# A change to a kernel

A Trainium2 kernel in raw Bass for eight cores. Each change is traced through the code before it is run; then its result is given, and at the end why.

## The inputs

From the reference program:

~~~python
D_MODEL = 1024
BATCH = 8
SEQ = 2048
DEPTH = 1
CTX_LEN = 256
GRID_W = 64
FOURIER_GROUPS = 4
FOURIER_GROUP_DIM = 128
FOURIER_WIDTH = FOURIER_GROUPS * FOURIER_GROUP_DIM
MLA_HEADS = 8
QK_NOPE_DIM = 64
QK_ROPE_DIM = 32
V_HEAD_DIM = 64
Q_LORA_RANK = 256
KV_LORA_RANK = 128
MIX_WIDTH = FOURIER_WIDTH + MLA_HEADS * V_HEAD_DIM
KV_COL = FOURIER_WIDTH + Q_LORA_RANK
IN_WIDTH = FOURIER_WIDTH + Q_LORA_RANK + KV_LORA_RANK + QK_ROPE_DIM
D_FF = -(-8 * D_MODEL // (3 * 256)) * 256
ROPE_BASE = 10000.0
NORM_EPS = 1e-6
Q_BLOCK = 128
def setup_inputs(seed: int = 0) -> dict:
    key = jax.random.key(seed)
    ks = jax.random.split(key, 20)
    f32 = jnp.float32
    def w(k, shape, fan_in):
        return jax.random.normal(k, shape, f32) * fan_in ** -0.5
    def gain(k, shape):
        return 1.0 + 0.1 * jax.random.normal(k, shape, f32)
    return {
        "x": jax.random.normal(ks[0], (BATCH, SEQ, D_MODEL), f32),
        "c": jax.random.normal(ks[1], (BATCH, D_MODEL), f32),
        "ctx": jax.random.normal(ks[2], (BATCH, CTX_LEN, D_MODEL), f32),
        "c_ctx": jax.random.normal(ks[3], (D_MODEL,), f32),
        "w_ada": w(ks[4], (DEPTH, D_MODEL, 6 * D_MODEL), D_MODEL),
        "b_ada": 0.02 * jax.random.normal(ks[5], (DEPTH, 6 * D_MODEL), f32),
        "g_pre_mix": gain(ks[6], (DEPTH, D_MODEL)),
        "g_post_mix": gain(ks[7], (DEPTH, D_MODEL)),
        "g_pre_ffn": gain(ks[8], (DEPTH, D_MODEL)),
        "g_post_ffn": gain(ks[9], (DEPTH, D_MODEL)),
        "w_in": w(ks[10], (DEPTH, D_MODEL, IN_WIDTH), D_MODEL),
        "g_q_a": gain(ks[11], (DEPTH, Q_LORA_RANK)),
        "w_q_b": w(ks[12], (DEPTH, Q_LORA_RANK, MLA_HEADS * (QK_NOPE_DIM + QK_ROPE_DIM)), Q_LORA_RANK),
        "g_kv_a": gain(ks[13], (DEPTH, KV_LORA_RANK)),
        "w_kv_b": w(ks[14], (DEPTH, KV_LORA_RANK, MLA_HEADS * (QK_NOPE_DIM + V_HEAD_DIM)), KV_LORA_RANK),
        "w_fourier": w(ks[15], (DEPTH, FOURIER_GROUPS, FOURIER_GROUP_DIM, FOURIER_GROUP_DIM), FOURIER_GROUP_DIM),
        "w_out": w(ks[16], (DEPTH, MIX_WIDTH, D_MODEL), MIX_WIDTH),
        "w_gate": w(ks[17], (DEPTH, D_MODEL, D_FF), D_MODEL),
        "w_up": w(ks[18], (DEPTH, D_MODEL, D_FF), D_MODEL),
        "w_down": w(ks[19], (DEPTH, D_FF, D_MODEL), D_FF),
    }
~~~

## The kernel

This version passes the check below. Parts that the changes do not touch are left out, as marked.

~~~python
from contextlib import ExitStack
import numpy as np
import ml_dtypes
import concourse.bass as bass
import concourse.mybir as mybir
from concourse.bass_utils import run_bass_kernel_spmd
F32 = mybir.dt.float32
BF16 = mybir.dt.bfloat16
AF = mybir.ActivationFunctionType
ALU = mybir.AluOpType
S = 2048
C = 256
D = 1024
NK = S + C
# ... lines 15 to 17 left out
SCALE = 96.0 ** -0.5
KB = 1024
# ... lines 20 to 28 left out
BLOCKS = [(hf, fb) for hf in range(2) for fb in range(6)]
def cols(fb):
    return 512 if fb < 5 else 256
# ... lines 32 to 39 stand in the diff
        q.append(("F", n))
        q += [("L", k + 2) for k in range(10) if last[k] == n]
        if n % 2 == 1:
            if t - 1 <= 15:
                q += [("X", t - 1), ("S", t - 1)]
# ... lines 45 to 51 stand in the diff
    q += [("Z", t) for t in range(8)]
    for n in range(44, 88):
        q.append(("F", n))
# ... lines 55 to 63 left out
def front():
    def queries(p):
        return [("br", p, gr, v) for gr in range(2) for v in range(2)] + [("bq", p, pr) for pr in range(4)]
# ... lines 67 to 77 stand in the diff
        for b, main in enumerate([("q", p, 0), ("q", p, 1), ("kv", p), ("kr", p), ("u", p, 0), ("u", p, 1), ("u", p, 2), ("u", p, 3)]):
            ev.append(main)
            if b == 0:
                ev += [("S", nt // 2), ("X", nt + 2)]
            if b == 1:
                ev += [("X", nt + 3), ("R", nt // 2 + 1)]
            if b == 3:
                ev += [("nq", p), ("S", nt // 2 + 1)]
            if b == 4:
                ev += [("Nq", p), ("nk", p)]
            if b == 5:
                ev.append(("Nk", p))
            if 2 <= b <= 5 and nt + b - 2 < TILE0[p + 2]:
                ev.append(("t", nt + b - 2))
            if b == 6:
                ev.append(("X", nt + 4))
            if b == 7:
                ev += [("X", nt + 5), ("R", nt // 2 + 2)]
# ... lines 96 to 101 left out
    ev += [("kv", 3), ("S", 8)] + todo[:2] + [("t", 14), ("kr", 3)] + todo[2:4] + [("t", 15), ("nk", 3)] + todo[4:6] + [("t", 16)] + todo[6:8]
    ev += [("Nk", 3), ("t", 17)] + todo[8:]
    todo = keys(3)
    ev += [("q", 4, 0)] + todo[:2] + [("q", 4, 1)] + todo[2:4] + [("kv", 4)] + todo[4:] + [("kr", 4), ("nq", 4), ("u", 4, 0), ("Nq", 4), ("nk", 4)]
    todo = keys(4) + queries(4)
    ev += [("u", 4, 1), ("Nk", 4), ("u", 4, 2)] + todo[:2] + [("u", 4, 3)] + todo[2:]
# ... lines 108 to 118 stand in the diff
        return nc.dram_tensor(name, list(shape), dt, kind="ExternalInput").ap()
    x_d = din("x", [S, D])
    ctx_d = din("ctx", [C, D])
# ... lines 122 to 129 left out
    win_d = din("w_in", [D, 960])
    wqb_d = din("w_q_b", [256, 1024])
    wkv_d = din("w_kv", [128, 1024])
    wf_d = din("w_f", [128, 512])
    wout_d = din("w_out", [D, D])
# ... lines 135 to 157 left out
    win = T("win", [128, 8, 960], BF16, R1 + 20 * KB)
# ... lines 159 to 171 left out
    wp = T("wp", [128, 8, 960], BF16, R6)
    wqb = T("wqb", [128, 2, 1024], BF16, R6 + 15 * KB)
    wkv = T("wkv", [128, 1024], BF16, R6 + 20 * KB)
# ... lines 175 to 194 left out
    p8x, p8o = p7x[0:2], p7x[2:4]
# ... lines 196 to 204 left out
    wout = T("wout", [128, 8, 1024], BF16, R6)
    PT = [T("PT%d" % i, [128, 1024], BF16, R7 + i * 2 * KB) for i in range(3)]
    G1 = T("G1", [128, 1024], F32, R8)
    G2 = T("G2", [128, 1024], F32, R8 + 4 * KB)
    o = R8 + 8 * KB
    wf = T("wf", [128, 4, 128], BF16, o); o += 1024
# ... lines 211 to 218 left out
    Acol = T("Acol", [128, 3, 8], F32, o); o += 96
    gqc = T("gqc", [128, 2], F32, o); o += 32
    gkvc = T("gkvc", [128, 1], F32, o); o += 32
# ... lines 222 to 225 left out
    rstd2 = T("rstd2", [128, 4], F32, o); o += 32
# ... lines 227 to 234 left out
    def pb(b, n=512, p0=0, p1=128):
        return psum[p0:p1, b, 0:n]
# ... lines 237 to 239 left out
        return psum[:, b:b + n, :].rearrange("p a b -> p (a b)").bitcast(BF16).rearrange("p (k t) -> p k t", k=8)
    tpx = [tpv(0, 1), tpv(1, 1)]
    tp7 = tpv(4, 2)
# ... lines 243 to 253 stand in the diff
            before["kv", g] = ("kv", g - 1)
    for g, old in ((1, 0), (2, 1), (4, 2)):
        before["q", g, 0], before["q", g, 1] = ("q", old, 0), ("q", old, 1)
# ... lines 257 to 268 left out
    def ntok(g):
        return C if g == CTX else 512
# ... lines 271 to 273 left out
        g = block_of(i)
        j = i - TILE0[g]
        return xT[g % 2][:, :, j * 128:(j + 1) * 128]
# ... lines 277 to 284 stand in the diff
    l_gate = [sem("l_gate%d" % i) for i in range(2)]
    l_tab, l_alt = sem("l_tab"), sem("l_alt")
    l_p7x = [sem("l_p7x%d" % i) for i in range(4)]
    l_x1 = [sem("l_x1_%d" % i) for i in range(2)]
    l_wg = [sem("l_wg%d" % i) for i in range(2)]
    l_p8x = [sem("l_p8x%d" % i) for i in range(2)]
# ... lines 291 to 297 stand in the diff
    p_kv, a_kvsq, p_kvn, a_kvln, a_kvrs, v_kvn = [sem(n) for n in ("p_kv", "a_kvsq", "p_kvn", "a_kvln", "a_kvrs", "v_kvn")]
    p_kr, v_kr, g_kr = [sem(n) for n in ("p_kr", "v_kr", "g_kr")]
    p_br, v_br, g_rq, p_bq, a_bq, v_bq = [sem(n) for n in ("p_br", "v_br", "g_rq", "p_bq", "a_bq", "v_bq")]
    p_bk, a_bk, v_bk, p_bv, a_bv, v_bv, g_vones = [sem(n) for n in ("p_bk", "a_bk", "v_bk", "p_bv", "a_bv", "v_bv", "g_vones")]
    p_s, a_exp, p_pv, v_den, v_cat = [sem(n) for n in ("p_s", "a_exp", "p_pv", "v_den", "v_cat")]
    v_eo, v_fold, v_end, v_prow, p_ch, v_pq, p_ea, v_ea, p_eb, v_four, p_wfo, v_wfo = [
        sem(n) for n in ("v_eo", "v_fold", "v_end", "v_prow", "p_ch", "v_pq", "p_ea", "v_ea", "p_eb", "v_four", "p_wfo", "v_wfo")]
    p_y, v_yc, v_ysq, a_ysq, g_yms, g_yrs, v_yt, g_x1, v_x1sq, a_x1sq, g_x1ms, g_x1rs, v_x1s, p_tp7, a_h2, v_h2 = [
        sem(n) for n in ("p_y", "v_yc", "v_ysq", "a_ysq", "g_yms", "g_yrs", "v_yt", "g_x1", "v_x1sq", "a_x1sq", "g_x1ms", "g_x1rs", "v_x1s", "p_tp7", "a_h2", "v_h2")]
    p_g, p_up, a_sg, v_act = [sem(n) for n in ("p_g", "p_up", "a_sg", "v_act")]
    p_z, a_zsq, g_zms, g_zrs, v_zt, g_zo, v_zo = [sem(n) for n in ("p_z", "a_zsq", "g_zms", "g_zrs", "v_zt", "g_zo", "v_zo")]
    def pe(e):
        def ada_cols(i, w, nns, b=7):
            cv = psum[:, b, 0:16].rearrange("p (n r) -> p n r", r=2)
            for nn in nns:
                for kc in range(8):
                    m = e.matmul(cv[:, nn, :], lhsT=w[:, kc, nn * 128:(nn + 1) * 128], rhs=sil_bf[:, kc, :], start=kc == 0, stop=kc == 7)
            if nn == 7:
                m.then_inc(p_ada, 1)
        def bias():
            for ch in range(8):
                c0 = ch * 128 if ch < 7 else 832
                for kc in range(8):
                    m = e.matmul(psum[:, bank["C", 0], 16 + ch * 2:18 + ch * 2], lhsT=win[:, kc, c0:c0 + 128], rhs=shb[:, kc, :], start=kc == 0, stop=kc == 7)
            m.then_inc(p_bias, 1)
        def freed(key):
            if key not in before:
                return
            old = before[key]
# ... lines 327 to 334 stand in the diff
                e.wait_ge(a_kvln, g + 1)
            elif kind == "q":
                e.wait_ge(v_qn, 2 * LAT[g] + old[2] + 1)
            elif kind == "kv":
                e.wait_ge(v_kvn, g + 1)
            elif kind == "kr":
                e.wait_ge(v_kr, g + 1)
            elif kind == "u":
                e.wait_ge(v_u if old[2] % 2 else a_u, 2 * LAT[g] + old[2] // 2 + 1)
            elif kind == "br":
                e.wait_ge(v_br, 4 * LAT[g] + 2 * old[2] + old[3] + 1)
            elif kind == "bq":
                e.wait_ge(a_bq, 4 * LAT[g] + old[2] + 1)
                e.wait_ge(v_bq, 4 * LAT[g] + old[2] + 1)
            elif kind == "bk":
                e.wait_ge(a_bk, 4 * g + old[2] + 1)
                e.wait_ge(v_bk, 4 * g + old[2] + 1)
            elif kind == "bv":
                e.wait_ge(v_bv if old[2] % 2 else a_bv, VEVEN[g] + old[2] // 2 + 1)
        def project(key, c0, done):
            g = key[1]
            b, t = bank[key], ntok(g)
            w, c0 = (wpc, c0 - 768) if g == CTX else (wp, c0)
            freed(key)
# ... lines 359 to 364 stand in the diff
        for ev in FRONT_PE:
            kind = ev[0]
            if kind == "t":
                i = ev[1]
# ... lines 369 to 374 stand in the diff
            elif kind == "A":
                e.wait_ge(c_sil, 1)
                e.wait_ge(l_sc, 16)
                ada_cols(0, wsc, range(8), bank[ev])
            elif kind == "C":
                e.wait_ge(l_sh, 16)
                freed(ev)
                ada_cols(1, wsh, range(8), bank[ev])
                e.wait_ge(v_shb, 1)
# ... lines 384 to 389 left out
            elif kind == "kv":
                if ev[1] == CTX:
                    e.wait_ge(a_t, 7)
                    e.wait_ge(v_t, 7)
                    e.wait_ge(g_wpc, 8)
                project(ev, 768, p_kv)
            elif kind == "kr":
# ... lines 397 to 399 left out
            elif kind == "nq":
# ... lines 401 to 404 left out
                for c in range(2):
                    m = e.matmul(pb(bank[ev]), lhsT=ones_bf[:], rhs=sq[:, c, :], start=c == 0, stop=c == 1)
                m.then_inc(p_qn, 1)
            elif kind == "nk":
# ... lines 409 to 411 left out
                e.matmul(pb(bank[ev], ntok(g)), lhsT=ones_bf[:], rhs=sk[:, 0:ntok(g)], start=True, stop=True).then_inc(p_kvn, 1)
            elif kind == "br":
# ... lines 414 to 420 stand in the diff
                m.then_inc(p_br, 1)
            elif kind == "bq":
                e.wait_ge(v_qn, 2 * LAT[ev[1]] + 2)
                freed(ev)
                for rc in range(2):
                    m = e.matmul(pb(bank[ev]), lhsT=wqb[:, rc, ev[2] * 128:(ev[2] + 1) * 128], rhs=qn[:, rc, :], start=rc == 0, stop=rc == 1)
                m.then_inc(p_bq, 1)
# ... lines 428 to 434 stand in the diff
                freed(ev)
                e.matmul(pb(bank[ev]), lhsT=kvn[:, ev[2] * 128:(ev[2] + 1) * 128], rhs=wkv[:, 512:1024], start=True, stop=True).then_inc(p_bv, 1)
        def scores(i):
            h, tq = UNITS[i // 9]
            sb = (i % 2) * 2
            if i == 0:
# ... lines 441 to 444 left out
                e.wait_ge(l_kr, 64)
            if i == 1:
                e.wait_ge(v_qn, 8)
            if i == 6:
                e.wait_ge(a_bk, 20)
                e.wait_ge(v_bk, 20)
                e.wait_ge(l_kr, 80)
            if i % 72 == 0:
                e.wait_ge(a_bq, 4 * (tq + 1))
                e.wait_ge(v_bq, 4 * (tq + 1))
                e.wait_ge(l_rq, 64 * (tq + 1))
# ... lines 456 to 461 left out
        def channels(ci):
# ... lines 463 to 469 left out
            for g in range(4):
                if ci < 16:
                    if ci == 0 and g == 0:
                        e.wait_ge(l_csc, 16)
# ... lines 474 to 510 left out
        def fold_wf(i):
            g, nh = i // 2, i % 2
# ... lines 513 to 519 left out
        def ada_between(i):
# ... lines 521 to 526 left out
            for n, at in GATE_AT.items():
                if at <= i < at + 8:
                    nh = (i - at) // 4
# ... lines 530 to 539 left out
        def y_between(i):
            for t, at in Y_AT.items():
                if at <= i < at + 8:
                    nh, c0 = (i - at) // 4, 2 * ((i - at) % 4)
# ... lines 544 to 594 left out
        for kind, n in SEQ:
# ... lines 596 to 634 left out
            elif kind == "Z":
# ... lines 636 to 640 left out
                if n >= 2:
                    e.wait_ge(v_zt, n - 1)
# ... lines 643 to 648 left out
    def act(e):
# ... lines 650 to 654 left out
        e.wait_ge(l_cvec, 16)
        e.activation(out=sil_bf[:], in_=csil[:], func=AF.Silu).then_inc(c_sil, 1)
        e.wait_ge(c_ones, 1)
        for ev in FRONT:
# ... lines 659 to 678 left out
            elif kind == "q":
                g, c = LAT[ev[1]], ev[2]
                e.wait_ge(p_q, 2 * g + c + 1)
                if g == 0:
                    e.wait_ge(v_bias, 1)
                elif c == 0:
                    e.wait_ge(v_qn, 2 * g)
                e.activation(out=sq[:, c, :], in_=pb(bank[ev]), func=AF.Square, bias=biasc[:, 4 + c, 0:1]).then_inc(a_qsq, 1)
            elif kind == "nq":
                g = LAT[ev[1]]
                e.wait_ge(p_qn, g + 1)
                e.activation(out=rbq[:], in_=pb(bank[ev]), func=AF.Ln, scale=1.0 / 256, bias=epst[:]).then_inc(a_qln, 1)
                e.wait_ge(a_qln, g + 1)
                e.activation(out=rbq[:], in_=rbq[:], func=AF.Exp, scale=-0.5).then_inc(a_qrs, 1)
            elif kind == "kv":
# ... lines 694 to 698 left out
                e.activation(out=sk[:, 0:t], in_=pb(bank[ev], t), func=AF.Square, bias=biasc[:, 6, r:r + 1]).then_inc(a_kvsq, 1)
            elif kind == "nk":
                g, t = ev[1], ntok(ev[1])
                e.wait_ge(p_kvn, g + 1)
                e.activation(out=rbk[:, 0:t], in_=pb(bank[ev], t), func=AF.Ln, scale=1.0 / 128, bias=epst[:]).then_inc(a_kvln, 1)
                e.wait_ge(a_kvln, g + 1)
                e.activation(out=rbk[:, 0:t], in_=rbk[:, 0:t], func=AF.Exp, scale=-0.5).then_inc(a_kvrs, 1)
            elif kind == "u" and ev[2] % 2 == 0:
                g, c = LAT[ev[1]], ev[2]
                e.wait_ge(p_u, 4 * g + c + 1)
                e.activation(out=UT[:, c, g * 512:(g + 1) * 512], in_=pb(bank[ev]), func=AF.Identity, bias=biasc[:, c, 0:1]).then_inc(a_u, 1)
            elif kind == "bq":
                g, pr = LAT[ev[1]], ev[2]
                e.wait_ge(p_bq, 4 * g + pr + 1)
                e.activation(out=QTl[g][0:64, 2 * pr, :], in_=pb(bank[ev], 512, 0, 64), func=AF.Copy).then_inc(a_bq, 1)
            elif kind == "bk":
                g, pr = ev[1:]
                e.wait_ge(p_bk, 4 * g + pr + 1)
                e.activation(out=kdst(g, 2 * pr + 1), in_=pb(bank[ev], ntok(g), 64, 128), func=AF.Copy).then_inc(a_bk, 1)
            elif kind == "bv" and ev[2] % 2 == 0:
                g, j = ev[1:]
                e.wait_ge(p_bv, TILE0[g] + j + 1)
                e.activation(out=Vt[:, vtile(g, j), :, 0:64], in_=pb(bank[ev]).rearrange("p (h d) -> p h d", h=8), func=AF.Copy).then_inc(a_bv, 1)
        done = {"y": 0, "X": 0}
        def ynorm(t):
# ... lines 724 to 727 left out
            if done["X"]:
                e.wait_ge(a_x1sq, done["X"])
# ... lines 730 to 734 left out
        def xnorm(t):
# ... lines 736 to 738 left out
            if done["X"]:
                e.wait_ge(a_x1sq, done["X"])
            e.wait_ge(g_x1rs, t - 3)
            done["X"] += 1
            e.activation(out=junk7[:], in_=p7x[c][:], func=AF.Square, scale=1.0 / 32, accum_out=ssq[:, c:c + 1]).then_inc(a_x1sq, 1)
        for i in range(NIT):
            e.wait_ge(p_s, i + 1)
            if i >= 3:
# ... lines 747 to 753 stand in the diff
            elif kind == "T" and n % 2:
                e.wait_ge(p_tp7, n + 1)
                for kc in range(4):
                    e.activation(out=h2T[:, kc, (n - 1) * 128:(n + 1) * 128], in_=tp7[:, kc, :], func=AF.Identity,
                                 scale=Acol[:, 2, kc:kc + 1], bias=modc[:, 3, kc, 0:1]).then_inc(a_h2, 1)
            elif kind == "F":
# ... lines 760 to 763 left out
            elif kind == "Z":
                q = (n % 2) * 2
                for nh in range(2):
                    e.wait_ge(p_z, 2 * n + nh + 1)
                    if n == 0 and nh == 0:
                        e.wait_ge(a_ysq, 10)
                        e.wait_ge(a_x1sq, 10)
                    if n or nh:
                        e.wait_ge(a_zsq, 2 * n + nh)
                    if n >= 2 and nh == 0:
                        e.wait_ge(g_zms, n - 1)
                    e.activation(out=junk7[:, 0:512], in_=pb(q + nh), func=AF.Square, scale=1.0 / 32, accum_out=ssq2[:, q + nh:q + nh + 1]).then_inc(a_zsq, 1)
    def dve(e):
        def cols_of(i, b=7):
# ... lines 778 to 780 left out
            e.wait_ge(l_small, 64)
            e.tensor_tensor(out=modc[:, j, :, 0], in0=cv[:, :, 0], in1=bcols[:, j * 8:(j + 1) * 8], op=ALU.add)
            e.tensor_tensor(out=modc[:, j, :, 1], in0=cv[:, :, 1], in1=bcols[:, j * 8:(j + 1) * 8], op=ALU.add).then_inc(v_ada, 1)
        e.memset(epst[:], EPS)
        e.memset(ones_bf[:], 1.0).then_inc(c_ones, 1)
        for ev in FRONT:
# ... lines 787 to 793 left out
            elif kind == "S":
# ... lines 795 to 798 left out
                e.tensor_scalar(out=xs(i)[:], in0=xst[i % 5][:], scalar1=rstd8[:, i % 8:i % 8 + 1], scalar2=None, op0=ALU.mult).then_inc(v_xs, 1)
            elif kind == "A":
                cols_of(0, bank[ev])
                e.wait_ge(v_ada, 1)
                for r in range(2):
                    e.scalar_tensor_tensor(out=Acol[:, r, :], in0=modc[:, 1, :, r], scalar=1.0, in1=gcols[:, 0, :], op0=ALU.add, op1=ALU.mult).then_inc(v_acol, 1)
# ... lines 805 to 811 stand in the diff
                e.tensor_copy(out=shb[:], in_=modc[:, 0, :, :]).then_inc(v_shb, 1)
# ... lines 813 to 824 stand in the diff
                if ev[1] != CTX:
                    g = LAT[ev[1]]
                    e.wait_ge(l_rope[g % 2], 16 * (g // 2 + 1))
                    if g:
                        e.wait_ge(g_kr, g)
                    e.scalar_tensor_tensor(out=kr1[96:128, :], in0=pb(b, 512, 64, 96), scalar=biasc[64:96, 7, 0:1], in1=ropet[g % 2][64:96, 0, :], op0=ALU.add, op1=ALU.mult)
                    e.scalar_tensor_tensor(out=kr2[96:128, :], in0=pb(b, 512, 96, 128), scalar=biasc[96:128, 7, 0:1], in1=ropet[g % 2][96:128, 1, :], op0=ALU.add, op1=ALU.mult).then_inc(v_kr, 1)
                else:
                    e.wait_ge(l_kr, 48)
                    e.tensor_scalar(out=krs[96:128, 0:C], in0=pb(b, C, 64, 96), scalar1=biasc[64:96, 7, 1:2], scalar2=None, op0=ALU.add).then_inc(v_kr, 1)
            elif kind == "Nq":
                g = LAT[ev[1]]
                e.wait_ge(a_qrs, g + 1)
                if g:
                    e.wait_ge(p_bq, 4 * g)
                for c in range(2):
                    e.scalar_tensor_tensor(out=qn[:, c, :], in0=pb(bank["q", ev[1], c]), scalar=biasc[:, 4 + c, 0:1], in1=rbq[:], op0=ALU.add, op1=ALU.mult).then_inc(v_qn, 1)
            elif kind == "Nk":
# ... lines 843 to 847 left out
                e.scalar_tensor_tensor(out=kvn[:, 0:t], in0=pb(bank["kv", g], t), scalar=biasc[:, 6, r:r + 1], in1=rbk[:, 0:t], op0=ALU.add, op1=ALU.mult).then_inc(v_kvn, 1)
            elif kind == "u" and ev[2] % 2:
                g, c = LAT[ev[1]], ev[2]
                e.wait_ge(p_u, 4 * g + c + 1)
                e.tensor_scalar(out=UT[:, c, g * 512:(g + 1) * 512], in0=pb(bank[ev]), scalar1=biasc[:, c, 0:1], scalar2=None, op0=ALU.add).then_inc(v_u, 1)
            elif kind == "br":
# ... lines 854 to 858 left out
                e.tensor_tensor(out=(rq2 if v else rq1)[:], in0=pb(bank[ev]), in1=ropet[g % 2][:, v, :], op=ALU.mult).then_inc(v_br, 1)
            elif kind == "bq":
                g, pr = LAT[ev[1]], ev[2]
                e.wait_ge(p_bq, 4 * g + pr + 1)
                e.tensor_copy(out=QTl[g][0:64, 2 * pr + 1, :], in_=pb(bank[ev], 512, 64, 128)).then_inc(v_bq, 1)
            elif kind == "bk":
                g, pr = ev[1:]
                e.wait_ge(p_bk, 4 * g + pr + 1)
                e.tensor_copy(out=kdst(g, 2 * pr), in_=pb(bank[ev], ntok(g), 0, 64)).then_inc(v_bk, 1)
            elif kind == "bv" and ev[2] % 2:
                g, j = ev[1:]
                e.wait_ge(p_bv, TILE0[g] + j + 1)
                e.tensor_copy(out=Vt[:, vtile(g, j), :, 0:64], in_=pb(bank[ev]).rearrange("p (h d) -> p h d", h=8)).then_inc(v_bv, 1)
        def fold_ends():
            e.wait_ge(a_u, 8)
# ... lines 874 to 878 left out
            e.tensor_tensor(out=u512[:], in0=UT[:, :, 512], in1=UT[:, :, 1536], op=ALU.add).then_inc(v_end, 1)
# ... lines 880 to 924 left out
        def inverse(u, part):
            sl = slice(part * 128, (part + 1) * 128)
# ... lines 927 to 955 left out
        def gate(n, nh):
            G = G1 if n == 4 else G2
            sl = slice(nh * 512, (nh + 1) * 512)
# ... lines 959 to 964 left out
        def yscale(t):
# ... lines 966 to 968 left out
            e.scalar_tensor_tensor(out=p7t[t % 2][:], in0=p7t[t % 2][:] if t < 6 else pb2(ybank(t)), scalar=rstd2[:, t % 4:t % 4 + 1], in1=G1[:], op0=ALU.mult, op1=ALU.mult).then_inc(v_yt, 1)
        def xscale(t):
# ... lines 971 to 973 left out
            e.tensor_scalar(out=p7xs[t % 4][:], in0=p7x[t % 4][:], scalar1=rstd[:, t % 4:t % 4 + 1], scalar2=None, op0=ALU.mult).then_inc(v_x1s, 1)
# ... lines 975 to 979 left out
        def ysquare(t):
# ... lines 981 to 986 left out
            e.scalar_tensor_tensor(out=junk7[:], in0=p7t[t % 2][:], scalar=1.0 / D, in1=p7t[t % 2][:], op0=ALU.mult, op1=ALU.mult, accum_out=ssq2[:, c:c + 1]).then_inc(v_ysq, 1)
        def xsquare(t):
# ... lines 989 to 993 left out
            e.scalar_tensor_tensor(out=junk7[:], in0=p7x[c][:], scalar=1.0 / D, in1=p7x[c][:], op0=ALU.mult, op1=ALU.mult, accum_out=ssq[:, c:c + 1]).then_inc(v_x1sq, 1)
# ... lines 995 to 1005 left out
        def ada_after(i):
            for n, at in ADA_AT.items():
                if i == at + 7:
                    cols_of(n)
                    if n == 2:
                        e.wait_ge(v_ada, 3)
                        e.scalar_tensor_tensor(out=Acol[:, 2, :], in0=modc[:, 4, :, 0], scalar=1.0, in1=gcols[:, 2, :], op0=ALU.add, op1=ALU.mult).then_inc(v_acol, 1)
            for n, at in GATE_AT.items():
                if i in (at + 3, at + 7):
                    gate(n, (i - at) // 4)
# ... lines 1016 to 1018 left out
        for i in range(NIT):
# ... lines 1020 to 1027 left out
            if i >= 11 and (i - 11) % 9 == 0 or i == NIT - 1:
                u = (i - 8) // 9
                quotient(u)
                if u == 0:
                    fold(2)
                    fold(3)
# ... lines 1034 to 1040 stand in the diff
            elif kind == "T" and n % 2:
                e.wait_ge(p_tp7, n + 1)
                for kc in range(4, 8):
                    e.tensor_scalar(out=h2T[:, kc, (n - 1) * 128:(n + 1) * 128], in0=tp7[:, kc, :], scalar1=Acol[:, 2, kc:kc + 1],
                                    scalar2=modc[:, 3, kc, 0:1], op0=ALU.mult, op1=ALU.add).then_inc(v_h2, 1)
            elif kind == "F":
# ... lines 1047 to 1049 left out
                e.wait_ge(p_up, n + 1)
                if n == 44:
                    e.wait_ge(p_z, 16)
# ... lines 1053 to 1059 stand in the diff
                    e.wait_ge(l_out[n % 2], 16 * (n // 2))
# ... lines 1061 to 1078 stand in the diff
        e.memset(mhalf[:], -0.5).then_inc(g_mhalf, 1)
        e.memset(Vt[:, 0:10, :, 64:128], 1.0).then_inc(g_vones, 1)
        nxs = 0
        for ev in FRONT:
            kind = ev[0]
            if kind == "S":
                i = 2 * ev[1]
                e.wait_ge(a_xrs, ev[1] + 1)
                e.tensor_scalar(out=xs(i)[:], in0=xst[i % 5][:], scalar1=rstd8[:, i % 8:i % 8 + 1], scalar2=1.0, op0=ALU.mult, op1=ALU.mult).then_inc(g_xs, 1)
                nxs = ev[1] + 1
            elif kind == "C":
                e.wait_ge(v_acol, 2)
# ... lines 1091 to 1096 stand in the diff
                e.wait_ge(v_wp, 8)
                e.memset(Vt[:, 10:18, :, 64:128], 1.0).then_inc(g_vones, 1)
            elif kind == "kr" and ev[1] != CTX:
                g = LAT[ev[1]]
                e.wait_ge(v_kr, ev[1] + 1)
                if g:
                    e.wait_ge(l_kr, 16 * ev[1])
                e.wait_ge(g_xs, nxs)
                e.wait_ge(g_wpc, 8)
# ... lines 1106 to 1108 left out
                e.tensor_tensor(out=krs[96:128, :], in0=kr1[96:128, :], in1=kr2[96:128, :], op=ALU.add).then_inc(g_kr, 1)
                e.wait_ge(g_kr, g + 1)
            elif kind == "br" and ev[3] == 1:
# ... lines 1112 to 1114 left out
                if g and gr == 0:
                    e.wait_ge(l_rq, 64 * g)
                e.tensor_tensor(out=Rq4[:, gr, :], in0=rq1[:], in1=rq2[:], op=ALU.add).then_inc(g_rq, 1)
        e.dma_start(out=csc[:], in_=csc_d).then_inc(l_csc, 16)
        e.wait_ge(p_t, 18)
# ... lines 1120 to 1132 stand in the diff
            e.dma_start(out=wst[k % 2][0][:, :, 0:n], in_=wgv[:, :, fb * 512:fb * 512 + n]).then_inc(l_wg[k % 2], 16)
            e.dma_start(out=wst[k % 2][1][:, :, 0:n], in_=wuv[:, :, fb * 512:fb * 512 + n]).then_inc(l_wg[k % 2], 16)
        def root(dst, ms, ms_done, ms_n, done):
            e.wait_ge(ms_done, ms_n)
            e.tensor_tensor(out=dst, in0=ms, in1=mhalf[:], op=ALU.pow).then_inc(done, 1)
        def yroot(t):
# ... lines 1139 to 1145 left out
            e.tensor_scalar(out=rstd2[:, c:c + 1], in0=ssq2[:, c:c + 1], scalar1=EPS, scalar2=1.0, op0=ALU.add, op1=ALU.mult).then_inc(g_yms, 1)
            root(rstd2[:, c:c + 1], rstd2[:, c:c + 1], g_yms, t + 1, g_yrs)
        def xroot(t):
# ... lines 1149 to 1155 left out
            e.tensor_scalar(out=rstd[:, c:c + 1], in0=ssq[:, c:c + 1], scalar1=EPS, scalar2=1.0, op0=ALU.add, op1=ALU.mult).then_inc(g_x1ms, 1)
            root(rstd[:, c:c + 1], rstd[:, c:c + 1], g_x1ms, t + 1, g_x1rs)
        def zroot(t):
            q = (t % 2) * 2
            e.wait_ge(a_zsq, 2 * t + 2)
            if t >= 2:
                e.wait_ge(v_zt, t - 1)
            e.tensor_scalar(out=ssq[:, q:q + 1], in0=ssq2[:, q:q + 1], scalar1=ssq2[:, q + 1:q + 2], scalar2=EPS, op0=ALU.add, op1=ALU.add).then_inc(g_zms, 1)
            root(rstd2[:, q:q + 1], ssq[:, q:q + 1], g_zms, t + 1, g_zrs)
        def residual(t):
            e.wait_ge(v_yt, t + 1)
            e.wait_ge(l_p7x[t % 4], 16 * (t // 4 + 1))
            e.tensor_tensor(out=p7x[t % 4][:], in0=p7x[t % 4][:], in1=p7t[t % 2][:], op=ALU.add).then_inc(g_x1, 1)
# ... lines 1169 to 1172 left out
            yroot(t)
            residual(t)
            xroot(t)
# ... lines 1176 to 1182 stand in the diff
                xroot(n)
            elif kind == "L":
                e.wait_ge(p_up, max(m for m, x in enumerate(SETS) if x[0] == n - 2) + 1)
                load_block(n)
            elif kind == "W":
                e.wait_ge(p_y, 16)
                if n < 3:
                    f0, f1 = ((0, 6), (6, 12), (12, 16))[n]
                    e.dma_start(out=wd0[:, f0:f1, :], in_=wdv[:, f0:f1, :]).then_inc(l_wdn, 16)
                else:
                    e.dma_start(out=wd1[:], in_=wdv[:, 16:22, :]).then_inc(l_wdn, 16)
            elif kind == "Z":
# ... lines 1195 to 1198 left out
                e.wait_ge(v_zt, n + 1)
                e.wait_ge(l_p8x[s], 16 * (n // 2 + 1))
                e.tensor_tensor(out=p8o[s][:], in0=p8o[s][:], in1=p8x[s][:], op=ALU.add).then_inc(g_zo, 1)
    def sp(e):
# ... lines 1203 to 1211 left out
        e.dma_start(out=csil[:], in_=cvecc_d).then_inc(l_cvec, 16)
        e.dma_start(out=ident[:], in_=ident_d).then_inc(l_ident, 16)
        for i in range(4):
            load_x(i)
        e.dma_start(out=gcols[:], in_=g4c_d).then_inc(l_small, 16)
        e.dma_start(out=bcols[:], in_=badac_d).then_inc(l_small, 16)
        e.dma_start(out=gqc[:], in_=gqc_d).then_inc(l_small, 16)
# ... lines 1219 to 1224 stand in the diff
        for ev in FRONT:
            kind = ev[0]
            if kind == "t" and 8 <= ev[1] + 5 < 18:
                load_x(ev[1] + 5)
            elif kind == "Nk":
# ... lines 1230 to 1235 left out
                e.dma_start(out=dst[64:96, :, :], in_=krs[96:128, 0:ntok(g)].unsqueeze(1).to_broadcast([32, 8, ntok(g)])).then_inc(l_kr, 16)
            elif kind == "bq" and ev[2] == 3:
                g = LAT[ev[1]]
                e.wait_ge(g_rq, 2 * g + 2)
                for hl in range(4):
                    e.dma_start(out=QTl[g][64:96, hl:8:4, :], in_=Rq4[hl * 32:(hl + 1) * 32, :, :]).then_inc(l_rq, 16)
                if g + 2 < 4:
                    load_rope(g + 2)
        for i, G, row in ((4, G1, 1), (5, G2, 3)):
            j = ADA[i]
            if i == 4:
                e.wait_ge(v_br, 16)
                e.wait_ge(v_kr, 5)
                e.wait_ge(p_bq, 16)
# ... lines 1250 to 1254 left out
            for nh in range(2):
                e.dma_start(out=tmpb[nh][:], in_=bada_d[j * 1024 + nh * 512:j * 1024 + (nh + 1) * 512].partition_broadcast(128)).then_inc(l_gate[i - 4], 16)
# ... lines 1257 to 1278 left out
        def load_p8(t):
# ... lines 1280 to 1282 left out
            e.dma_start(out=p8x[s][:], in_=x1_d[t * 128:(t + 1) * 128, :]).then_inc(l_p8x[s], 16)
        load_p8(0)
        load_p8(1)
        for t in range(15):
            e.wait_ge(g_zo, t + 1)
            e.dma_start(out=out_d[t * 128:(t + 1) * 128, :], in_=p8o[t % 2][:]).then_inc(l_out[t % 2], 16)
            if t + 2 < 16:
                load_p8(t + 2)
        for nh in range(2):
            e.wait_ge(v_zo, nh + 1)
            sl = slice(nh * 512, (nh + 1) * 512)
# ... lines 1294 to 1335 left out
def _prep(inp, b):
# ... lines 1337 to 1339 left out
    wqb = inp["w_q_b"][0]
# ... lines 1341 to 1345 left out
    wkv = np.concatenate([wkvb[:, :, :64].reshape(128, 512), wkvb[:, :, 64:].reshape(128, 512)], axis=1)
# ... lines 1347 to 1372 left out
~~~

## The check

Each version is built for the chip and then run in the instruction-level simulator with its race detector on. The run must end, and the outputs must be finite and agree with the reference within bounds. A version can fail by a data race, a semaphore race, a deadlock, NaN or inf, wrong values, a read of memory that it has not written, or a refusal by the build. The simulator fills memory that was never written with NaN and refuses most reads of bytes that still belong to an earlier tile.

## Change 1, to the kernel above

~~~diff
--- before.py
+++ after.py
@@ -32,8 +32,8 @@
 SETS = [(k, fi, tq) for k, (hf, fb) in enumerate(BLOCKS) for fi in range(cols(fb) // 128) for tq in range(2)]
 SETS = sorted(SETS[:16], key=lambda x: x[2]) + SETS[16:]
 def sequence():
-    q = [("y", 6), ("y", 7), ("T", 0), ("T", 1), ("T", 2), ("T", 3), ("S", 4), ("S", 5), ("X", 6), ("S", 6), ("F", 0), ("T", 4), ("X", 7), ("S", 7),
-         ("F", 1), ("T", 5), ("F", 2), ("T", 6), ("y", 8), ("F", 3), ("T", 7), ("F", 4)]
+    q = [("y", 6), ("y", 7), ("T", 0), ("T", 1), ("S", 4), ("T", 2), ("T", 3), ("S", 5), ("Y", 6), ("Y", 7), ("X", 6), ("S", 6), ("F", 0), ("T", 4),
+         ("X", 7), ("S", 7), ("F", 1), ("T", 5), ("F", 2), ("T", 6), ("y", 8), ("Y", 8), ("F", 3), ("T", 7), ("F", 4)]
     last = {k: max(n for n, x in enumerate(SETS) if x[0] == k) for k in range(12)}
     t = 9
     for n in range(5, 44):
@@ -45,7 +45,7 @@
             if 8 <= t - 2 <= 15:
                 q.append(("T", t - 2))
             if t < 16:
-                q.append(("y", t))
+                q += [("y", t), ("Y", t)]
             if t in (16, 18, 20, 22):
                 q.append(("W", (t - 16) // 2))
             t += 1
@@ -67,11 +67,11 @@
     def keys(p):
         return [("bk", p, pr) for pr in range(4)] + [("bv", p, j) for j in range(TILE0[p + 1] - TILE0[p])]
     ev = [("X", 0), ("X", 1), ("R", 0), ("S", 0), ("X", 2), ("X", 3), ("R", 1), ("S", 1)] + [("t", i) for i in range(4)] + [("A", 0)]
-    ev += [("q", 0, 0), ("q", 0, 1), ("kv", 0), ("C", 0), ("u", 0, 0), ("u", 0, 1), ("kr", 0), ("nq", 0), ("u", 0, 2), ("Nq", 0), ("nk", 0),
-           ("u", 0, 3), ("Nk", 0), ("W", 0), ("X", 4), ("X", 5), ("R", 2)]
+    ev += [("C", 0), ("u", 0, 0), ("kr", 0), ("q", 0, 0), ("q", 0, 1), ("u", 0, 1), ("kv", 0), ("u", 0, 2), ("W", 0), ("nq", 0), ("u", 0, 3),
+           ("Nq", 0), ("nk", 0), ("Nk", 0)]
     b = queries(0)
-    ev += b[:2] + [("S", 2)] + b[2:4] + [("X", 6), ("X", 7), ("R", 3)] + b[4:5] + [("t", 4)] + b[5:6] + [("S", 3), ("t", 5)] + b[6:]
-    ev += [("X", 8), ("X", 9), ("R", 4), ("t", 6), ("t", 7)]
+    ev += b[:2] + [("X", 4)] + b[2:4] + [("X", 5), ("R", 2)] + b[4:5] + [("S", 2), ("X", 6)] + b[5:6] + [("X", 7), ("R", 3)] + b[6:7]
+    ev += [("S", 3), ("t", 4)] + b[7:] + [("t", 5), ("X", 8), ("X", 9), ("R", 4), ("t", 6), ("t", 7)]
     todo = keys(0)
     for p in (1, 2):
         nt = TILE0[p + 1]
@@ -108,11 +108,12 @@
     return ev
 FRONT = front()
 def front_pe():
-    ev = [x for x in FRONT if x[0] != "C"]
-    at = ev.index(("u", 0, 1)) + 1
-    return ev[:at] + [("C", 0)] + ev[at:]
+    first = [("q", 0, 0), ("q", 0, 1), ("kv", 0), ("kr", 0), ("u", 0, 0), ("u", 0, 1), ("u", 0, 2), ("C", 0), ("u", 0, 3)]
+    ev = [x for x in FRONT if x not in first]
+    at = ev.index(("A", 0)) + 1
+    return ev[:at] + first + ev[at:]
 FRONT_PE = front_pe()
-FILLS = [e for e in FRONT_PE if e[0] in ("A", "C", "kr", "u", "nq", "nk", "br", "bq", "bk", "bv")]
+FILLS = [e for e in FRONT_PE if e[0] in ("A", "kr", "u", "nq", "nk", "br", "bq", "bk", "bv") and e != ("u", 0, 2)]
 def build():
     nc = bass.Bass("TRN2", target_bir_lowering=False)
     def din(name, shape, dt=F32):
@@ -243,11 +244,13 @@
     wada_v = wada_d.rearrange("(kc p) n -> p kc n", p=128)
     wgv = wg_d.rearrange("(kc p) n -> p kc n", p=128)
     wuv = wu_d.rearrange("(kc p) n -> p kc n", p=128)
+    winv = win_d.rearrange("(kc p) n -> p kc n", p=128)
     wdv = wd_d.rearrange("(fc p) n -> p fc n", p=128)
     def rotation(keys, n):
         return {k: (i % n, i // n + 1) for i, k in enumerate(keys)}
     bank = {key: 5 + i % 3 for i, key in enumerate(FILLS)}
     before = {key: FILLS[i - 3] for i, key in enumerate(FILLS) if i >= 3}
+    bank["u", 0, 2], bank["C", 0] = 0, 1
     for g in range(5):
         bank["q", g, 0], bank["q", g, 1], bank["kv", g] = 2, 3, 4
         if g:
@@ -277,8 +280,8 @@
     st = ExitStack()
     def sem(name):
         return st.enter_context(nc.semaphore(name))
-    l_cvec, l_ident, l_small, l_win, l_sc, l_sh, l_wq, l_csc, l_wout, l_wf, l_wdn, l_kr, l_rq = [
-        sem(n) for n in ("l_cvec", "l_ident", "l_small", "l_win", "l_sc", "l_sh", "l_wq", "l_csc", "l_wout", "l_wf", "l_wdn", "l_kr", "l_rq")]
+    l_cvec, l_ident, l_small, l_win, l_winu, l_sc, l_sh, l_wq, l_csc, l_wout, l_wf, l_wdn, l_kr, l_rq = [
+        sem(n) for n in ("l_cvec", "l_ident", "l_small", "l_win", "l_winu", "l_sc", "l_sh", "l_wq", "l_csc", "l_wout", "l_wf", "l_wdn", "l_kr", "l_rq")]
     l_x = [sem("l_x%d" % i) for i in range(5)]
     l_rope = [sem("l_rope%d" % i) for i in range(2)]
     l_wa = [sem("l_wa%d" % i) for i in range(2)]
@@ -291,7 +294,7 @@
     l_out = [sem("l_out%d" % i) for i in range(2)]
     c_ones, c_sil, v_rep, g_mhalf = sem("c_ones"), sem("c_sil"), sem("v_rep"), sem("g_mhalf")
     p_ada, v_ada, v_acol, p_gate, v_gsum, v_gate = [sem(n) for n in ("p_ada", "v_ada", "v_acol", "p_gate", "v_gsum", "v_gate")]
-    v_wp, g_wpc, v_shb, p_bias, v_bias, v_wq, v_wkv = [sem(n) for n in ("v_wp", "g_wpc", "v_shb", "p_bias", "v_bias", "v_wq", "v_wkv")]
+    v_wp, v_wpu, g_wpc, v_shb, p_bias, v_bias, g_wq, g_wkv = [sem(n) for n in ("v_wp", "v_wpu", "g_wpc", "v_shb", "p_bias", "v_bias", "g_wq", "g_wkv")]
     a_xsq, a_xln, a_xrs, g_xs, v_xs, p_t, a_t, v_t = [sem(n) for n in ("a_xsq", "a_xln", "a_xrs", "g_xs", "v_xs", "p_t", "a_t", "v_t")]
     p_u, a_u, v_u = sem("p_u"), sem("a_u"), sem("v_u")
     p_q, a_qsq, p_qn, a_qln, a_qrs, v_qn = [sem(n) for n in ("p_q", "a_qsq", "p_qn", "a_qln", "a_qrs", "v_qn")]
@@ -327,8 +330,6 @@
             kind, g = old[0], old[1]
             if kind == "A":
                 e.wait_ge(v_ada, 1)
-            elif kind == "C":
-                e.wait_ge(v_bias, 1)
             elif kind == "nq":
                 e.wait_ge(a_qln, LAT[g] + 1)
             elif kind == "nk":
@@ -359,6 +360,8 @@
             for kc in range(8):
                 if key == ("q", 0, 0):
                     e.wait_ge(v_wp, kc + 1)
+                if key == ("u", 0, 0):
+                    e.wait_ge(v_wpu, kc + 1)
                 m = e.matmul(pb(b, t), lhsT=w[:, kc, c0:c0 + 128], rhs=xT[g % 2][:, kc, 0:t], start=kc == 0, stop=kc == 7)
             m.then_inc(done, 1)
         e.wait_ge(l_ident, 16)
@@ -369,6 +372,10 @@
                 e.wait_ge(v_xs if i % 2 else g_xs, i // 2 + 1)
                 if i >= 2:
                     e.wait_ge(v_t if i % 2 else a_t, i // 2)
+                if i == 4:
+                    e.wait_ge(a_u, 2)
+                if i == 5:
+                    e.wait_ge(v_bias, 1)
                 for kc in range(8):
                     m = e.transpose(out=tpx[i % 2][:, kc, :], in_=xs(i)[:, kc * 128:(kc + 1) * 128], identity=ident[:])
                 m.then_inc(p_t, 1)
@@ -414,7 +421,7 @@
                 gr, v = ev[2:]
                 b = bank[ev]
                 e.wait_ge(v_qn, 2 * LAT[ev[1]] + 2)
-                e.wait_ge(v_wq, 2)
+                e.wait_ge(g_wq, 2)
                 freed(ev)
                 for rc in range(2):
                     m = e.matmul(pb(b), lhsT=wqb[:, rc, 512 + v * 256 + gr * 128:640 + v * 256 + gr * 128], rhs=qn[:, rc, :], start=rc == 0, stop=rc == 1)
@@ -428,7 +435,7 @@
             elif kind == "bk":
                 g, t = ev[1], ntok(ev[1])
                 e.wait_ge(v_kvn, g + 1)
-                e.wait_ge(v_wkv, 1)
+                e.wait_ge(g_wkv, 1)
                 freed(ev)
                 e.matmul(pb(bank[ev], t), lhsT=wkv[:, ev[2] * 128:(ev[2] + 1) * 128], rhs=kvn[:, 0:t], start=True, stop=True).then_inc(p_bk, 1)
             elif kind == "bv":
@@ -747,7 +754,7 @@
                 e.wait_ge(p_pv, i - 2)
             e.activation(out=PT[i % 3][:], in_=pb2((i % 2) * 2), func=AF.Exp).then_inc(a_exp, 1)
         for kind, n in SEQ:
-            if kind == "y":
+            if kind == "Y":
                 ynorm(n)
             elif kind == "X":
                 xnorm(n)
@@ -805,7 +812,10 @@
                 e.wait_ge(v_acol, 2)
                 e.wait_ge(l_win, 16)
                 for kc in range(8):
-                    e.tensor_scalar(out=wp[:, kc, :], in0=win[:, kc, :], scalar1=Acol[:, 0, kc:kc + 1], scalar2=None, op0=ALU.mult).then_inc(v_wp, 1)
+                    e.tensor_scalar(out=wp[:, kc, 512:960], in0=win[:, kc, 512:960], scalar1=Acol[:, 0, kc:kc + 1], scalar2=None, op0=ALU.mult).then_inc(v_wp, 1)
+                e.wait_ge(l_winu, 16)
+                for kc in range(8):
+                    e.tensor_scalar(out=wp[:, kc, 0:512], in0=win[:, kc, 0:512], scalar1=Acol[:, 0, kc:kc + 1], scalar2=None, op0=ALU.mult).then_inc(v_wpu, 1)
             elif kind == "C":
                 cols_of(1, bank[ev])
                 e.wait_ge(v_ada, 2)
@@ -813,12 +823,6 @@
                 e.wait_ge(p_bias, 1)
                 e.tensor_copy(out=biasc[:], in_=psum[:, bank[ev], 16:32].rearrange("p (n r) -> p n r", r=2)).then_inc(v_bias, 1)
                 e.wait_ge(v_bias, 1)
-            elif kind == "W":
-                e.wait_ge(l_wq, 32)
-                e.wait_ge(l_small, 64)
-                for rc in range(2):
-                    e.tensor_scalar(out=wqb[:, rc, :], in0=wqb[:, rc, :], scalar1=gqc[:, rc:rc + 1], scalar2=SCALE, op0=ALU.mult, op1=ALU.mult).then_inc(v_wq, 1)
-                e.tensor_scalar(out=wkv[:], in0=wkv[:], scalar1=gkvc[:, 0:1], scalar2=None, op0=ALU.mult).then_inc(v_wkv, 1)
             elif kind == "kr":
                 b = bank[ev]
                 e.wait_ge(p_kr, ev[1] + 1)
@@ -1034,7 +1038,7 @@
                     place_ends()
                     replicate()
         for kind, n in SEQ:
-            if kind == "y":
+            if kind == "Y":
                 yscale(n)
             elif kind == "S":
                 xscale(n)
@@ -1053,7 +1057,8 @@
                 e.tensor_tensor(out=act_of(fc)[:, tq * 512:(tq + 1) * 512], in0=sg[n % 2][:], in1=pb(7), op=ALU.mult).then_inc(v_act, 1)
             elif kind == "Z":
                 q = (n % 2) * 2
-                e.wait_ge(g_zrs, n + 1)
+                if n < 15:
+                    e.wait_ge(g_zrs, n + 1)
                 if n < 2:
                     e.wait_ge(l_x1[n % 2], 128)
                 else:
@@ -1061,18 +1066,23 @@
                 if n < 15:
                     e.scalar_tensor_tensor(out=p8o[n % 2][:], in0=pb2(q), scalar=rstd2[:, q:q + 1], in1=G2[:], op0=ALU.mult, op1=ALU.mult).then_inc(v_zt, 1)
                 else:
-                    e.wait_ge(l_p8x[1], 128)
                     for nh in range(2):
                         sl = slice(nh * 512, (nh + 1) * 512)
-                        e.scalar_tensor_tensor(out=p8o[1][:, sl], in0=pb(q + nh), scalar=rstd2[:, q:q + 1], in1=G2[:, sl], op0=ALU.mult, op1=ALU.mult).then_inc(v_zt, 1)
-                        e.wait_ge(v_zt, 16 + nh)
-                        e.tensor_tensor(out=p8o[1][:, sl], in0=p8o[1][:, sl], in1=p8x[1][:, sl], op=ALU.add).then_inc(v_zo, 1)
+                        e.wait_ge(a_zsq, 2 * n + nh + 1)
+                        e.tensor_tensor(out=p8o[1][:, sl], in0=G2[:, sl], in1=pb(q + nh), op=ALU.mult).then_inc(v_zt, 1)
+                    e.wait_ge(l_p8x[1], 128)
+                    e.wait_ge(v_zt, 17)
+                    e.wait_ge(g_zrs, n + 1)
+                    for nh in range(2):
+                        sl = slice(nh * 512, (nh + 1) * 512)
+                        e.scalar_tensor_tensor(out=p8o[1][:, sl], in0=p8o[1][:, sl], scalar=rstd2[:, q:q + 1], in1=p8x[1][:, sl], op0=ALU.mult, op1=ALU.add).then_inc(v_zo, 1)
     def pool(e):
         def load_ada(i, w, done):
             j = ADA[i]
             e.dma_start(out=w[:], in_=wada_v[:, :, j * 1024:(j + 1) * 1024]).then_inc(done, 16)
         load_ada(0, wsc, l_sc)
-        e.dma_start(out=win[:], in_=win_d.rearrange("(kc p) n -> p kc n", p=128)).then_inc(l_win, 16)
+        e.dma_start(out=win[:, :, 512:960], in_=winv[:, :, 512:960]).then_inc(l_win, 16)
+        e.dma_start(out=win[:, :, 0:512], in_=winv[:, :, 0:512]).then_inc(l_winu, 16)
         load_ada(1, wsh, l_sh)
         e.dma_start(out=wqb[:], in_=wqb_d.rearrange("(c p) n -> p c n", p=128)).then_inc(l_wq, 16)
         e.dma_start(out=wkv[:], in_=wkv_d).then_inc(l_wq, 16)
@@ -1091,6 +1101,12 @@
                 e.wait_ge(l_win, 16)
                 for kc in range(8):
                     e.tensor_scalar(out=wpc[:, kc, :], in0=win[:, kc, 768:960], scalar1=Acol[:, 1, kc:kc + 1], scalar2=None, op0=ALU.mult).then_inc(g_wpc, 1)
+            elif kind == "W":
+                e.wait_ge(l_wq, 32)
+                e.wait_ge(l_small, 64)
+                for rc in range(2):
+                    e.tensor_scalar(out=wqb[:, rc, :], in0=wqb[:, rc, :], scalar1=gqc[:, rc:rc + 1], scalar2=SCALE, op0=ALU.mult, op1=ALU.mult).then_inc(g_wq, 1)
+                e.tensor_scalar(out=wkv[:], in0=wkv[:], scalar1=gkvc[:, 0:1], scalar2=1.0, op0=ALU.mult, op1=ALU.mult).then_inc(g_wkv, 1)
             elif kind == "nk" and ev[1] == 0:
                 e.wait_ge(p_bias, 1)
                 e.wait_ge(g_wpc, 8)
@@ -1120,13 +1136,13 @@
         load_ada(2, wring[0], l_wa[0])
         e.wait_ge(p_u, 16)
         load_ada(3, wring[1], l_wa[1])
-        e.wait_ge(p_bq, 16)
-        e.dma_start(out=wout[:], in_=wout_d.rearrange("(kc p) n -> p kc n", p=128)).then_inc(l_wout, 16)
-        e.dma_start(out=wf[:], in_=wf_d.rearrange("d (g m) -> d g m", g=4)).then_inc(l_wf, 16)
         e.wait_ge(p_ada, 3)
         load_ada(4, wring[0], l_wa[0])
         e.wait_ge(p_ada, 4)
         load_ada(5, wring[1], l_wa[1])
+        e.wait_ge(p_bq, 16)
+        e.dma_start(out=wout[:], in_=wout_d.rearrange("(kc p) n -> p kc n", p=128)).then_inc(l_wout, 16)
+        e.dma_start(out=wf[:], in_=wf_d.rearrange("d (g m) -> d g m", g=4)).then_inc(l_wf, 16)
         def load_block(k):
             fb = BLOCKS[k][1]
             n = cols(fb)
@@ -1176,7 +1192,7 @@
         e.wait_ge(p_pv, NIT)
         load_block(1)
         for kind, n in SEQ:
-            if kind == "y":
+            if kind == "Y":
                 yroot(n)
                 residual(n)
             elif kind == "X":
@@ -1219,6 +1235,7 @@
         e.dma_start(out=gkvc[:], in_=gkvc_d).then_inc(l_small, 16)
         e.wait_ge(l_sh, 16)
         load_rope(0)
+        e.wait_ge(l_wq, 32)
         for i in range(4, 8):
             load_x(i)
         load_rope(1)
~~~

### Trace

1. The hunks, in order.
 - `sequence()`: "y" is split into "y" (PE) and "Y" (norm, scale and root).
 - `front()`: new order after `("A", 0)`, with C first; X/R/S/t are moved.
 - `front_pe()`: a fixed first list. FILLS drops C and u(0,2).
 - `winv` is added; `bank["u",0,2], bank["C",0] = 0, 1`.
 - New semaphores l_winu, v_wpu, g_wq, g_wkv; v_wq and v_wkv go.
 - PE: the C case of `freed` is removed; waits on v_wpu, a_u 2 (tile 4) and v_bias (tile 5) are added; br and bk use g_wq and g_wkv.
 - ACT, DVE and Pool tails use "Y".
 - DVE: wp is built in two column halves; W moves to Pool; Z for n = 15 is reworked.
 - Pool: win DMA is split; the wout/wf loads come after load_ada 4 and 5.
 - SP waits on l_wq before load_x(4).

2. SEQ split. Does every "Y" come after its "y"? y 6, y 7 come before Y 6, Y 7; y 8 before Y 8; the loop adds both together for t up to 15. T 0 to 3 and S 4, S 5 now come before Y 6. X 6 on Pool and ACT follows Y 6. The bodies of `ynorm`, `yroot` and PE "y" are partly left out, so finer bank counts cannot be formed; the printed order of the pairs shows no inversion.

3. FILLS and banks. PE order is A, q0, q1, kv, kr, u0, u1, u2, C, u3, W, nq, and so on. FILLS is A(5), kr(6), u0(7), u1(5), u3(6), nq(7), nk(5), br(6). u1 waits v_ada 1 for A; u3 waits v_kr 1; nq waits a_u 1; nk waits v_u 1. This follows the PE order.

4. Banks 0 and 1. Does u(0,2) write bank 0 while tile 2 is still being copied? Even tiles go to `tpx[0]`, odd ones to `tpx[1]`. `project` for q reads all four tiles of xT[0], so their copies must be waited for; the printed lines do not show that wait, which lies in lines left out. Afterwards `if i == 4: e.wait_ge(a_u, 2)` holds tile 4 until ACT has read u2 from bank 0 (u0 and u2 are a_u 1 and 2), and `if i == 5: e.wait_ge(v_bias, 1)` holds bank 1 until biasc is copied.

5. The win halves. DMA 512:960 raises l_win, 0:512 raises l_winu. q, kv and kr use columns 512 and up, after v_wp 8; u uses 0:512, with `e.wait_ge(v_wpu, kc + 1)` at u0. Pool's wpc reads 768:960 after l_win. Pool's later memset of `Vt[:, 10:18]` waits p_bias, g_wpc and v_wp, but not v_wpu: may it overwrite win columns still being read, if the two alias? PE waits v_wpu 8 at u0 before the bias matmuls that raise p_bias, so p_bias covers it. Those bias matmuls read win columns of both halves, and PE has by then seen v_wp 8, which DVE raises after l_win, and v_wpu 8, which DVE raises only after both loads.

6. W on Pool. wqb is scaled after l_wq 32 and l_small 64; g_wq reaches 2, g_wkv 1. Operands are SBUF, legal for Pool. br waits g_wq 2 and comes before bq on PE; bk waits g_wkv 1 and comes before bv. SP's `e.wait_ge(l_wq, 32)` waits for DMAs that Pool issues at its start with no printed wait before them, so no cycle forms.

7. Is there a cycle at C? DVE does A, then C: it needs p_ada 2 from PE C, which follows u2. PE needs v_wp, v_wpu, l_sh and v_ada, all earlier on DVE or loads. PE then waits v_shb, DVE raises it, PE raises p_bias, DVE copies biasc and raises v_bias. None of that waits on ACT's u0. The chain ends.

8. Who sees biasc written before reading it? The only writer is DVE's C: `e.tensor_copy(out=biasc[:], ...).then_inc(v_bias, 1)`. DVE's own readers follow `e.wait_ge(v_bias, 1)`. On ACT the printed wait is inside q: `if g == 0: e.wait_ge(v_bias, 1)`. The old FRONT had q(0,0), q(0,1), kv before u(0,0), so that wait covered u0. The new one is `("C", 0), ("u", 0, 0), ("kr", 0), ("q", 0, 0)`. ACT now meets u0 first:
 `e.wait_ge(p_u, 4 * g + c + 1)`, which is p_u 1, then `e.activation(out=UT[:, c, ...], ..., bias=biasc[:, c, 0:1])`.
 Does p_u 1 imply v_bias? PE raises p_u 1 at u0, before u1, u2 and the C matmuls, so before p_bias. DVE writes biasc only after p_bias. Thus p_u 1 comes ahead of the write, and nothing from the write reaches ACT's u0.

9. Could another wait on ACT close it? Before u0, ACT has done the Silu and X, R and even-t events, and the handling of A and C if any. Lines 659 to 678 are left out; no printed line of ACT waits v_bias other than q's. The wait kept inside q for g = 0 is what would be needed if no C branch there waits. PE's new v_bias wait sits at tile 5, after u0 on PE, and does not order ACT's u0.

10. Consequence. ACT's u0 reads biasc[:, 0, 0:1] while DVE's copy into the same bytes is ordered after neither that read nor before it. On the likely timing the read comes first, since PE still has u1, u2, eight groups of ada columns, a round trip through DVE and eight bias groups to do. The bytes would then be unwritten, NaN-filled, and UT columns 0:512 of chunk 0 would carry it. u2 on ACT follows q in FRONT, so it is covered.

11. Remaining places. Z at n = 15: both halves wait a_zsq 31 and 32, which ACT raises after reading the bank, so DVE and ACT do not meet there; the final op waits v_zt 17 (15 + 2), g_zrs 16 and l_p8x[1] 128, and each half adds to v_zo for SP. PSUM is only one input of the tensor_tensor. The wout load still waits p_bq 16; its new place behind p_ada 4 delays it, and ADA chunks 2 and 3 come from loads issued earlier, so no cycle is visible in the printed lines.

12. Weighing. The banks, win halves and W move close. The biasc read on ACT at u(0,0) has no printed wait between it and DVE's write, on every schedule. It would be reported as two unordered accesses to SBUF; the NaN that follows is the second candidate. The hidden ACT lines are the only doubt. The forecast is a data race on biasc.

Verdict before the run: it fails with a data race (chance of passing: 13 in 100).

### Result

The version read memory that it had not written, or went out of bounds.

~~~text
RuntimeError: Attempt to read data for sbuf tensor biasc_158 (id: 121) accessed memory that's uninitialized
~~~

## Trying a fix

Steps 8 to 10 found this fault: the tensor biasc_158 (id 121) is `biasc`, which ACT reads at ("u", 0, 0) before DVE's copy. A wait for `v_bias` 1 must stand before that activation; q's wait covers the later ACT readers.

~~~diff
--- before.py
+++ after.py
@@ -714,4 +714,6 @@
                 g, c = LAT[ev[1]], ev[2]
                 e.wait_ge(p_u, 4 * g + c + 1)
+                if g == 0 and c == 0:
+                    e.wait_ge(v_bias, 1)
                 e.activation(out=UT[:, c, g * 512:(g + 1) * 512], in_=pb(bank[ev]), func=AF.Identity, bias=biasc[:, c, 0:1]).then_inc(a_u, 1)
             elif kind == "bq":
~~~

ACT's first u read now follows the copy. The wait closes no cycle in the printed lines: PE reaches the bias matmuls through q, kv, kr, u0, u1 and u2 without needing `a_u`, and first asks for `a_u` 1 at nq, after C. The main remaining risk is a fault hidden so far, such as the `wf` load that now waits for `p_ada` 4, while the place of its consumers is left out. A pass is likely. Chance of passing: 82 in 100.

The patched version passed the check.

The run confirms that the added wait removes the unwritten read, and that no second fault hid behind it in this check; the patched version was not run on a chip. The patch cures the fault and keeps the whole change. It gives up no needed overlap: the held read needs the bias, and the q events behind it on ACT waited for `v_bias` already. The printed code shows no other place to mend.

## Why change 1 failed

A wait orders what follows it in its own engine's queue, and work on another engine only through a semaphore raised after it. PE's p_u 1 says nothing about a copy that DVE makes later. Before the change, the old `front()` put `("q", 0, 0)` first, so q's wait covered u as well.

A chip would be harmed too: the Trainium skill's overview says that engines run in parallel and synchronize only through semaphores. Where the read comes first, the bias added to UT would be whatever the bytes held (not run).

The trace in hindsight. Steps 8 to 10 reached the cause; step 12 chose the wrong kind of failure. Step 10 says "The bytes would then be unwritten", which is what the run reported. Step 12 then ranked "two unordered accesses to SBUF" first, without a ground for expecting the race report before the check on unwritten bytes.

The printed code pointed the other way. Step 10 itself lists the work that PE still has to do after p_u 1, so the read very likely comes before the write, and `biasc` has no earlier printed writer. The check's own text lists a read of unwritten memory as a failure of its own. The missing order is real; it was met first as an unwritten read. Step 12's "the NaN that follows" as second candidate fell short too: the read itself was refused.

Step 10's wording, "ordered after neither that read nor before it", is muddled. What holds is that no printed wait orders the two. The patched version passed with that one wait added, which bears this out.

To carry over. When an event list shared by several engines is reordered, check for each engine whether a wait kept in one branch still comes before every read or write it used to cover; if the first read precedes the buffer's only write, expect a report of unwritten memory.
